# A change to a kernel

A Trainium2 kernel in Tile. Each change is traced through the code before it is run; then its result is given, and at the end why.

## The inputs

From the reference program:

~~~python
D_MODEL = 2048
BATCH = 1
SEQ = 256
DEPTH = 1
CHUNK = 64
N_MIXERS = 2
EPS = 1e-6
GLA_HEADS = 4
GLA_KEY_WIDTH = D_MODEL // 2
GLA_VAL_WIDTH = D_MODEL
GLA_DK = GLA_KEY_WIDTH // GLA_HEADS
GLA_DV = GLA_VAL_WIDTH // GLA_HEADS
GLA_GATE_RANK = 16
GLA_GATE_TEMP = 16.0
GLA_IN_WIDTH = 2 * GLA_KEY_WIDTH + 2 * GLA_VAL_WIDTH + GLA_GATE_RANK
S5_WIDTH = D_MODEL // 2
S5_GROUP = 16
S5_GROUPS = S5_WIDTH // S5_GROUP
S5_STATE = 64
S5_DT_MIN = 1e-3
S5_DT_MAX = 1e-1
S5_EIG_CLIP = -1e-4
MLP_HIDDEN = 4 * D_MODEL
N_HEADS = 8
HEAD_DIM = 128
ATTN_W = N_HEADS * HEAD_DIM
MOBA_BLOCK = 256
MOBA_TOPK = 3
MOBA_QCHUNK = 64
N_BUCKETS = 32
MAX_DISTANCE = 128
LRU_W = D_MODEL // 2
LRU_BLOCKS = 8
LRU_BW = LRU_W // LRU_BLOCKS
LRU_CONV = 4
LRU_C = 8.0
SC_W = D_MODEL // 2
SC_CONV = 3
D_FF = 4 * D_MODEL
N_BRANCH = 3
IN_SPLITS = (ATTN_W, ATTN_W, ATTN_W, LRU_W, LRU_W, SC_W, SC_W, SC_W, N_BRANCH * D_MODEL)
N_IN = sum(IN_SPLITS)
_drawn_inputs = setup_inputs
def setup_inputs(seed=0):
    out = dict(first_inputs(seed))
    for name, value in second_inputs(seed + 1).items():
        if name != "x":
            out[name + "_2"] = value
    return out
def setup_inputs(seed=0):
    import zlib
    import numpy as np
    out = dict(_drawn_inputs(seed))
    spreads = {}
    factors = {'gla_o_norm': 5.062,
     'mlp_norm': 2.989,
     'norm_mix_g_2': 2.793,
     'gate_b_2': 8.0,
     'rel_table_2': 6.578,
     'lru_ba_2': 64.0,
     'lru_bx_2': 28.693,
     'norm_mlp_g_2': 11.793,
     'final_g_2': 7.798,
     'lru_conv_b_2': 7.747}
    for name, (base, spread) in spreads.items():
        noise = np.random.default_rng([zlib.crc32(name.encode()), seed]).standard_normal(out[name].shape)
        drawn = base * np.exp(spread * noise) if base else spread * noise
        out[name] = __import__('jax').numpy.asarray(drawn.astype(out[name].dtype))
    for name, factor in factors.items():
        out[name] = (out[name] * factor).astype(out[name].dtype)
    return out
~~~

## The kernel

This version passes the check below. Parts that the changes do not touch are left out, as marked.

~~~python
import math
from contextlib import ExitStack
import numpy as np
import concourse.bass as bass
from concourse import mybir
from concourse.masks import make_identity
F32 = mybir.dt.float32
F32R = mybir.dt.float32r
AF = mybir.ActivationFunctionType
ALU = mybir.AluOpType
AX = mybir.AxisListType
D = 2048
S = 256
KB = 512
EPS = 1e-6
LOOK = 3
RAW = 3
BUDGET = 1
WARM = 8
NSLOT = 26
class Job:
    def __init__(self, w, kts, act, ev, key, need=None, pre=None, swap=False):
        self.w, self.kts, self.act, self.ev, self.key, self.swap = w, kts, act, ev, key, swap
        self.need = need or (lambda kt: ())
        self.pre = pre
def two_blocks(tc, A, out):
    nc = tc.nc
    es = ExitStack()
    with es:
        cp = es.enter_context(tc.tile_pool(name="cp", bufs=1))
        rawp = es.enter_context(tc.tile_pool(name="rawp", bufs=RAW))
        whp = es.enter_context(tc.tile_pool(name="whp", bufs=LOOK + 1))
        slp = es.enter_context(tc.tile_pool(name="slp", bufs=NSLOT))
        t2p = es.enter_context(tc.tile_pool(name="t2p", bufs=5))
        t1p = es.enter_context(tc.tile_pool(name="t1p", bufs=6))
        smp = es.enter_context(tc.tile_pool(name="smp", bufs=24))
        ps = es.enter_context(tc.tile_pool(name="ps", bufs=2, space=bass.MemoryType.PSUM))
        dr = es.enter_context(tc.tile_pool(name="dr", bufs=1, space=bass.MemoryType.DRAM))
        es.enter_context(tc.manual_schedule())
        V, ACT, PE, POOL = nc.vector, nc.scalar, nc.tensor, nc.gpsimd
        def slot(shape, dt=F32, name="s"):
            return slp.tile(shape, dt, name=name, tag="s")
        def t2(name="t2", shape=(128, 512)):
            return t2p.tile(list(shape), F32, name=name, tag="t2")
        def t1(name="t1"):
            return t1p.tile([128, 256], F32, name=name, tag="t1")
        def sm(n, name="sm"):
            return smp.tile([128, n], F32, name=name, tag="sm")
        def tpt(shape, name="tp"):
            return ps.tile(shape, F32, name=name, tag="tp", bufs=2)
        def flat(ap):
            return ap.rearrange("p a b -> p (a b)")
        active, gens = [], {}
        turn = {"now": None, "held": None}
        def start(key, gen):
            rec = [gen, None, False, key]
            gens[key] = rec
            active.append(rec)
            return rec
        def advance(rec):
            outer, turn["now"] = turn["now"], rec
            try:
                rec[1] = next(rec[0]) or 0
            except StopIteration:
                rec[2] = True
                active.remove(rec)
            turn["now"] = outer
        def done(key):
            return key in gens and gens[key][2]
        def tick():
            ready = []
            for rec in list(active):
                w = rec[1]
                if rec[2]:
                    continue
                if w is None:
                    advance(rec)
                elif isinstance(w, tuple):
                    if done(w):
                        ready.append(rec)
                elif w > 0:
                    rec[1] -= 1
                else:
                    ready.append(rec)
            for rec in ready[:BUDGET if len(active) < 5 else BUDGET + 1]:
                if not rec[2]:
                    advance(rec)
        def drain(key):
            rec = gens[key]
            while not rec[2]:
                if isinstance(rec[1], tuple):
                    drain(rec[1])
                advance(rec)
        xres = cp.tile([128, 2, D], F32, name="xres")
        cst = cp.tile([128, 128], F32, name="cst")
        ident = cst
        cols = cp.tile([128, 164], F32, name="cols")
        colA, colB = cols[:, 0:48], cols[:, 48:164]
        ones = cp.tile([128, 128], F32, name="ones")
        chm = cp.tile([128, 256], F32, name="chm")
        Dch = cp.tile([128, 8, 4], F32, name="Dch")
        hb2 = cp.tile([128, 16], F32, name="hb2")
        sp2 = cp.tile([128, 8], F32, name="sp2")
        offB = {n: sum(k for _, k in VEC_B[:i]) for i, (n, _) in enumerate(VEC_B)}
        def bc(n, kt):
            o = offB[n] + kt
            return colB[:, o:o + 1]
# ... lines 108 to 111 left out
        def plan():
            for j in jobs:
                first = len(halves)
                for g in range(0, len(j.kts), 4):
                    ks = j.kts[g:g + 4]
                    ci = len(chunks)
                    chunks.append((j, ks))
                    for h in range(0, 4, 2):
                        halves.append([j, ci, h, ks[h:h + 2], False, False])
                halves[first][4] = True
                halves[-1][5] = True
        def dma_chunk(pieces=1, between=None):
            ci = st["dma"]
# ... lines 125 to 128 left out
            raw = rawp.tile([128, 4, KB], F32, name="raw")
# ... lines 130 to 137 left out
        def split_half(hooks=(None, None)):
# ... lines 139 to 142 left out
            j, ci, h = halves[s][:3]
            while st["dma"] <= ci:
                dma_chunk()
            src = raws[ci][:, h:h + 2, :]
            wh = whp.tile([128, 2, KB], F32R, name="wh")
            wl = whp.tile([128, 2, KB], F32R, name="wl")
            whs[s] = (wh, wl)
            if ci == 0:
                for i in range(2):
# ... lines 152 to 154 left out
                    V.tensor_tensor(wl[:, i], src[:, i], wh[:, i].bitcast(F32), op=ALU.subtract)
            else:
                ACT.activation(flat(wh), flat(src), AF.Copy)
                V.tensor_tensor(flat(wl), flat(src), flat(wh.bitcast(F32)), op=ALU.subtract)
            if h == 2:
                del raws[ci]
                while st["dma"] < min(ci + RAW + 1, len(chunks)) and not st["hold"]:
                    dma_chunk()
        def mm(o, l, r, a, b):
            PE.matmul(o, l, r, start=a, stop=b)
        def swapped(s, acc, x, wh, wl, first, last):
            def long(n, i):
                mm(acc[n], wh[:, i, n * 128:(n + 1) * 128], flat(x[i]), first and i == 0, last and i == 1)
            def short(n, i):
                mm(acc[n][:, 0:256], wl[:, i, n * 128:(n + 1) * 128], x[i][:, 0, :], False, False)
# ... lines 170 to 172 left out
            elif first:
                order = [(f, n + m, i) for n in (0, 2) for f in (long, short) for m in range(2) for i in range(2)]
            else:
                order = [(f, n, i) for f in ((long, short) if s % 2 == 0 else (short, long)) for n, i in both]
            for f, n, i in order:
                f(n, i)
        def products(s, j, acc, x, wh, wl, first, last, toks=(0, 1)):
            if j.swap:
                swapped(s, acc, x, wh, wl, first, last)
            else:
                for i in range(2):
                    a, b = first and i == 0, last and i == 1
                    for t in toks:
                        xh = x[i][:, 0, t * 128:(t + 1) * 128]
                        xl = x[i][:, 1, t * 128:(t + 1) * 128]
                        mm(acc[t], xh, wh[:, i], a, False)
                        mm(acc[t], xh, wl[:, i], False, False)
                        mm(acc[t], xl, wh[:, i], False, b)
        def run():
            acc = None
            for s in range(len(halves)):
                j, ci, h, ks, is_first, is_last = halves[s]
                for k in ks:
                    for key in j.need(k):
                        drain(key)
                if is_first:
                    if j.pre:
                        j.pre()
                    acc = [ps.tile([128, KB], F32, name="acc", tag="acc", bufs=6) for _ in range(4 if j.swap else 2)]
                look = min(LOOK, 1 + s // 3)
                while st["split"] <= min(s + look, len(halves) - 1):
                    split_half()
                if s == len(halves) - 4:
                    for t in range(2):
                        j.ev.early(t)
                        for q in range(s, s + 4):
                            x = [j.act(k) for k in halves[q][3]]
                            if not halves[q][5]:
                                products(q, j, acc, x, *whs[q], False, q == s + 2, (t,))
                                continue
                            j.ev.most(acc, t)
                            wh, wl = whs[q]
                            for h in range(2):
                                c = slice(h * 256, (h + 1) * 256)
                                o = ps.tile([128, KB], F32, name="acc", tag="acc", bufs=6)[:, c]
                                products(q, j, [o, o], x, wh[:, :, c], wl[:, :, c], True, True, (t,))
                                j.ev.part(o, t, h)
                        j.ev.scale(t)
# ... lines 221 to 223 left out
                if is_last:
                    start(j.key, j.ev(acc))
                tick()
            while active:
                tick()
        def pair_transpose(src, pr, name="tp"):
            tp = tpt([128, 2, 256], name)
            for i in range(2):
                for t in range(2):
                    PE.transpose(tp[:, i, t * 128:(t + 1) * 128], src(t, 2 * pr + i), ident)
            return tp
        def act_tile(name):
            return slot([128, 2, 2, 256], F32R, name)
        def split_pair(dst, src, mul=None):
            h, l = dst[:, :, 0, :], dst[:, :, 1, :]
            if mul is None:
                ACT.activation(h, src, AF.Copy)
                V.tensor_tensor(l, src, h.bitcast(F32), op=ALU.subtract)
            else:
                ACT.activation(h, src, AF.Copy, scale=mul)
                V.scalar_tensor_tensor(l, src, mul, h.bitcast(F32), op0=ALU.mult, op1=ALU.subtract)
        def split_cols(dst, src, cols):
            for i in range(2):
                split_one(dst, src, i, cols[i])
        def split_one(dst, src, i, col):
            h, l = dst[:, i, 0, :], dst[:, i, 1, :]
            ACT.activation(h, src[:, i, :], AF.Copy, scale=col)
            V.scalar_tensor_tensor(l, src[:, i, :], col, h.bitcast(F32), op0=ALU.mult, op1=ALU.subtract)
        def split_any(d, src, pr, cols, mul):
            if cols is None:
                split_pair(d, src, mul)
            else:
                split_cols(d, src, cols[2 * pr:2 * pr + 2])
        def g_moves(full, turned):
            while turn["held"] is not None and turn["held"] is not turn["now"]:
                yield turn["held"][3]
            turn["held"] = turn["now"]
            blk = t2p.tile([128, 2, 4, 4, 32], F32, name="blk", tag="blk", bufs=1)
            for t in range(2):
                V.transpose(blk[:, t].rearrange("p f q c -> p (f q c)"), full(t))
            to = turned.rearrange("p f (t q c) -> p f t q c", t=2, q=4)
            fr = blk.rearrange("p t f q c -> p f t q c")
            for a in range(4):
                yield 0
                for z in range(4):
                    o, i = to[32 * z:32 * z + 32, :, :, a, :], fr[32 * a:32 * a + 32, :, :, z, :]
                    if z % 2:
                        ACT.activation(o, i, AF.Copy)
                    else:
                        V.tensor_copy(o, i)
            turn["held"] = None
        def g_turn(full, name, b, cols, mul, rest=1):
            turned = slot([128, 4, 256], F32, "turned")
            yield from g_moves(full, turned)
            for pr in range(2):
                if rest or not pr:
                    yield 0
                d = T[name, 2 * b + pr] = act_tile("a")
                split_any(d, turned[:, 2 * pr:2 * pr + 2, :], pr, cols, mul)
        def g_split(full, name, b, cols=None, mul=None):
            if b < (2 if name == "o1" else 3):
                yield from g_turn(full, name, b, cols, mul)
                return
            def src(t, i):
                return full(t)[:, i * 128:(i + 1) * 128]
# ... lines 289 to 291 left out
            for pr in range(2):
                d = T[name, 2 * b + pr] = act_tile("a")
                split_any(d, tps[pr], pr, cols, mul)
                if pr == 0:
                    yield 0
        def g_sum(acc, dst):
            for n in range(4):
                r = t1("right")
                ACT.activation(r, acc[n][:, 256:512], AF.Copy)
                V.tensor_tensor(dst[:, n, :], acc[n][:, 0:256], r, op=ALU.add)
        def g_rows_cols(acc, dst, cols=None):
            rows = []
            for t in range(2):
                y = t2("rows")
                if cols is None:
                    ACT.activation(y, acc[t], AF.Copy)
                elif t == 0:
                    ACT.activation(y, acc[t], AF.Copy, scale=cols[:, t:t + 1])
                else:
                    V.tensor_scalar(y, acc[t], cols[:, t:t + 1], None, op0=ALU.mult)
                rows.append(y)
            yield 0
            yield from g_moves(lambda t: rows[t], dst)
        def over4(ap):
            return ap[:, None, :].to_broadcast([128, 4, 256])
        def g_bcast(dst, cols):
            dgs = []
            for t in range(2):
                dg = t1("diag")[:, 0:128]
                V.tensor_scalar(dg, ident, cols[:, t:t + 1], None, op0=ALU.mult)
                dgs.append(dg)
            yield 1
            tp = tpt([128, 256], "rb")
            for t in range(2):
                mm(tp[:, t * 128:(t + 1) * 128], ones, dgs[t], True, True)
            yield 0
            V.tensor_copy(dst, tp)
# ... lines 329 to 341 left out
        def xblk(t, b):
            return xres[:, t, b * KB:(b + 1) * KB]
        def xsub(t, b, i):
            return xres[:, t, b * KB + i * 128:b * KB + (i + 1) * 128]
        def sumsq(ss, t, b):
            junk = t2("junk")
            ACT.activation(junk, xblk(t, b), AF.Square, accum_out=ss[:, t, b:b + 1])
        def total(dst, ss):
            V.tensor_reduce(dst, ss, axis=AX.X, op=ALU.add)
        T = {}
        def keep(name, n):
            T[name] = cp.tile([128, n], F32, name=name)
            return T[name]
        def stats(name):
            T[name] = cp.tile([128, 2, 4], F32, name=name)
            return T[name]
# ... lines 358 to 360 left out
        def load_x(b):
            nc.sync.dma_start(xres[:, :, b * KB:(b + 1) * KB], xd[:, :, b * KB:(b + 1) * KB])
        def load_xt(b, k0=0, k1=4, q=nc.sync):
            if b < 2 and k0 == 0:
                T["xt", b] = slot([128, 4, 256], F32, "xt")
            elif b >= 2:
                T["xt", b] = T["xt", b - 2]
            q.dma_start(T["xt", b][:, k0:k1, :], xtd[:, 4 * b + k0:4 * b + k1, :])
        def prep_xt(b):
            for pr in range(2):
                d = T["x1", 2 * b + pr] = act_tile("a")
                for i in range(2):
                    split_one(d, T["xt", b][:, 2 * pr:2 * pr + 2, :], i, colA[:, 4 * b + 2 * pr + i:4 * b + 2 * pr + i + 1])
                    yield 0
        def prep_x(name, b, cols):
            yield from g_split(lambda t: xblk(t, b), name, b, cols=cols)
        def acts(name):
            return lambda k: T[name, k // 2][:, k % 2]
        def x_need(name):
            return lambda k: ((name, k // 4),) if k >= 4 else ()
        rs1 = keep("rs1", 2)
        rs1h = keep("rs1h", 2)
        R1 = keep("R1", 256)
        R1q = keep("R1q", 256)
        def g_rs1():
# ... lines 386 to 398 left out
            V.tensor_scalar(rs1h, rs1, 0.5, None, op0=ALU.mult)
            yield from g_bcast(R1, rs1)
            V.tensor_scalar(R1q, R1, 1.0 / 16.0, None, op0=ALU.mult)
        def ev_q(hf):
            def f(acc):
                q = T["qT", hf] = slot([128, 4, 256], F32, "qT")
                if hf:
                    yield from g_rows_cols(acc, q)
                else:
                    g_sum(acc, q)
                yield ("rs1",)
                V.tensor_tensor(q, q, over4(R1q), op=ALU.mult)
            return f
        def pre_glow():
            wgl = T["wgl"] = t1p.tile([128, 16, 16], F32, name="wgl", tag="t1")
            wgu = T["wgu"] = slot([96, 1024], F32, "wgu")
            nc.sync.dma_start(wgl, w_in[:, 6144:6160].rearrange("(k p) n -> p k n", p=128))
            for i in range(6):
                nc.sync.dma_start(wgu[16 * i:16 * i + 16, :], A["gla_w_gate_up"][0])
            start(("glow",), g_glow())
        def g_glow():
# ... lines 420 to 446 left out
            E = T["E"] = [slot([128, 4, 256], F32, "E") for _ in range(2)]
            U = [slot([128, 4, 256], F32, "U") for _ in range(2)]
# ... lines 449 to 485 left out
            for hf in range(2):
                V.tensor_tensor(E[hf], E[hf], over4(R1), op=ALU.mult)
                yield 0
        def ev_k(hf):
            def f(acc):
                k = T["kT", hf] = slot([128, 4, 256], F32, "kT")
                yield from g_rows_cols(acc, k)
                yield ("glow",)
                V.tensor_tensor(k, k, T["E"][hf], op=ALU.mult)
            return f
        def ev_v(h):
            def f(acc):
                T["v", h] = slot([128, 2, KB], F32, "v")
                ACT.activation(T["v", h][:, 0, :], acc[0], AF.Copy, scale=rs1[:, 0:1])
                V.tensor_scalar(T["v", h][:, 1, :], acc[1], rs1[:, 1:2], None, op0=ALU.mult)
                start(("head", h), g_head(h))
                yield 0
            return f
        def g_head(h):
# ... lines 505 to 509 left out
            P = t2("P", (128, 384))
# ... lines 511 to 513 left out
            for c in (3, 2, 1, 0):
                r0 = 64 * (c % 2)
                base = 0 if c < 2 else 128
                o = sc[r0:r0 + 64, base + 64 * c:base + 256]
                for i in range(2):
                    mm(o, kT[:, k0 + i, 64 * c:64 * c + 64], qc[i][:, 64 * c:256], i == 0, i == 1)
                if c:
# ... lines 521 to 524 left out
                    qc = [nq[:, i, :] for i in range(2)]
                yield 1 if c else 0
            V.tensor_copy(P[0:64, 0:384], sc[0:64, 0:384])
            V.tensor_copy(P[64:128, 64:256], sc[64:128, 64:256])
# ... lines 529 to 534 left out
            for t in range(2):
                po = tpt([128, KB], "po")
                mm(po, P[:, t * 128:(t + 1) * 128], v[:, 0, :], True, t == 0)
                if t == 1:
                    mm(po, P[:, 256:384], v[:, 1, :], False, True)
                junk = t2("junk")
                ACT.activation(junk, po, AF.Square, accum_out=so[:, t:t + 1])
# ... lines 542 to 547 left out
        def ev_r(h):
            def f(acc):
                drain(("head", h))
                oh, cc = T["oh", h], T[f"cc{h}"]
                gt = []
                for t in range(2):
                    th = t2("th")
                    ACT.activation(th, acc[t], AF.Tanh, scale=rs1h[:, t:t + 1])
                    V.scalar_tensor_tensor(oh[:, t, :], th, 1.0, oh[:, t, :], op0=ALU.add, op1=ALU.mult)
                    V.scalar_tensor_tensor(oh[:, t, :], acc[t], cc[:, t:t + 1], oh[:, t, :], op0=ALU.mult, op1=ALU.mult)
                yield 1
                yield from g_split(lambda t: oh[:, t, :], "o1", h,
                                   cols=[bc("o_norm", i) for i in range(4)])
            return f
        def norm_tail(ss, n, name, cols):
            for t in range(2):
                sumsq(ss, t, n)
            yield 0
            yield from prep_x(name, n, cols)
        def finish_norm(key, ss, names):
            def g():
                tot = sm(2, "tot")
                total(tot, ss)
                rsqrt(names[0], tot, D, "n")
                V.tensor_tensor(names[1], names[0], names[0], op=ALU.mult)
                yield 0
            start(key, g())
        def ev_out1(n):
            def f(acc):
                for t in range(2):
                    V.tensor_tensor(xblk(t, n), acc[t], xblk(t, n), op=ALU.add)
                yield 0
                yield from norm_tail(T["ss2"], n, "x2", [bc("mlp_norm", 4 * n + i) for i in range(4)])
                if n == 3:
                    finish_norm("rs2", T["ss2"], (T["rs2"], T["rs2q"]))
            return f
        def job(w, c0, nk, act, ev, key, need=None, pre=None, swap=False):
            jobs.append(Job(w[:, c0:c0 + KB], list(range(nk)), act, ev, key, need, pre, swap))
        X1 = acts("x1")
        nx1 = x_need("x1")
        job(w_in, 0, 16, X1, ev_q(0), ("q", 0), nx1, swap=True)
        job(w_in, KB, 16, X1, ev_q(1), ("q", 1), pre=pre_glow)
        for hf in range(2):
            job(w_in, 1024 + hf * KB, 16, X1, ev_k(hf), ("k", hf))
        for h in range(4):
            job(w_in, 2048 + h * KB, 16, X1, ev_v(h), ("v", h))
        for h in range(4):
            job(w_in, 4096 + h * KB, 16, X1, ev_r(h), ("r", h))
        for n in range(4):
            job(A["gla_w_out"][0], n * KB, 16, acts("o1"), ev_out1(n), ("out1", n), lambda k: (("r", k // 4),))
        stats("ss2"), keep("rs2", 2), keep("rs2q", 2)
        def mlp(tag, w_up, w_down, xname, xkeys, rskey, rsq, ev_last):
            for hf in range(2):
                for jn in range(8):
                    def ev(acc, hf=hf, jn=jn):
                        ys = []
                        for t in range(2):
                            y = t2("up")
                            ACT.activation(y, acc[t], AF.Relu)
                            V.tensor_tensor(y, y, acc[t], op=ALU.mult)
                            ys.append(y)
                        yield 0
                        yield from g_turn(lambda t: ys[t], (tag, hf), jn, None, None, 0)
                    job(w_up, hf * 4096 + jn * KB, 16, acts(xname), ev, (tag + "up", hf, jn),
                        (lambda k: ((xkeys, k // 4),)) if hf == 0 and jn == 0 else None)
                for n in range(4):
                    def lhs(k, hf=hf):
                        return T[(tag, hf), k // 2][:, k % 2]
                    if hf == 0:
                        def ev(acc, n=n):
                            drain(rskey)
                            for t in range(2):
                                V.scalar_tensor_tensor(xblk(t, n), acc[t], rsq[:, t:t + 1], xblk(t, n), op0=ALU.mult, op1=ALU.add)
                            yield 0
                    else:
                        ev = ev_last(n)
                    job(w_down[hf * 4096:(hf + 1) * 4096, :], n * KB, 32, lhs, ev, (tag + "dn", hf, n),
                        (lambda k, hf=hf: ((tag + "up", hf, k // 4),)) if n == 0 else None,
                        pre=pre_dn.get((tag, hf, n)))
        def bcast(dst, ap, n):
            POOL.dma_start(dst, bass.AP(tensor=ap.tensor, offset=ap.offset, ap=[[0, 128], [1, n]]))
        pre_dn = {}
        def pre_fn():
            T["fn"] = [slot([128, 1024], F32, "fn") for _ in range(2)]
            for i in range(2):
                bcast(T["fn"][i], A["final_norm"][i * 1024:(i + 1) * 1024], 1024)
        pre_dn["m1", 1, 0] = pre_fn
        stats("ss3"), stats("ss4"), keep("r1", 2), keep("r12", 2), keep("r12s", 2), keep("r12q", 2)
        T["R12"] = R1
        def g_r12():
            tot, tot2, r2 = sm(2, "tot3"), sm(2, "tot4"), sm(2, "r2")
            r1 = T["r1"]
            total(tot, T["ss3"])
            total(tot2, T["ss4"])
            rsqrt(r1, tot, D, "r1")
            V.tensor_tensor(tot2, tot2, r1, op=ALU.mult)
            V.tensor_tensor(tot2, tot2, r1, op=ALU.mult)
            rsqrt(r2, tot2, D, "r2")
            V.tensor_tensor(T["r12"], r1, r2, op=ALU.mult)
            V.tensor_scalar(T["r12q"], T["r12"], float(128 ** -0.5), None, op0=ALU.mult)
            V.tensor_tensor(T["r12s"], T["r12"], T["r12"], op=ALU.mult)
            yield from g_bcast(T["R12"], T["r12"])
        def ev_last1(n):
            def f(acc):
                for t in range(2):
                    V.scalar_tensor_tensor(xblk(t, n), acc[t], T["rs2q"][:, t:t + 1], xblk(t, n), op0=ALU.mult, op1=ALU.add)
                for t in range(2):
                    sumsq(T["ss3"], t, n)
                    V.tensor_tensor(xblk(t, n), xblk(t, n), T["fn"][n // 2][:, (n % 2) * KB:(n % 2 + 1) * KB], op=ALU.mult)
                yield 0
                yield from norm_tail(T["ss4"], n, "x3", [bc("norm_mix", 4 * n + i) for i in range(4)])
                if n == 3:
                    start(("r12",), g_r12())
            return f
        mlp("m1", A["mlp_w_up"][0], A["mlp_w_down"][0], "x2", "out1", "rs2", T["rs2q"], ev_last1)
        w2 = A["w_in_2"][0]
        X3 = acts("x3")
        r12 = T["r12"]
        def scol(j, kt):
            o = 16 + 8 * j + kt
            return colA[:, o:o + 1]
        def rows_scaled(acc, name, dst=None):
            drain(("r12",))
            d = dst if dst is not None else slot([128, 2, KB], F32, name)
            for t in range(2):
                ACT.activation(d[:, t, :], acc[t], AF.Copy, scale=r12[:, t:t + 1])
            return d
        def ev_cols(name, scale):
            def f(acc):
                drain(("r12",))
                d = T[name] = slot([128, 4, 256], F32, "col")
                yield from g_rows_cols(acc, d, T[scale])
            return f
        def ev_sx(b):
            def f(acc):
                bs, cx = T["sb", b], T["sc", b]
                xs = slot([128, 4, 256], F32, "xs")
                g_sum(acc, xs)
                yield ("sc", b)
                yield ("sb", b)
                V.tensor_tensor(flat(cx), flat(cx), flat(xs), op=ALU.mult)
                yield 0
                for c in range(4):
                    kt = 4 * b + c
                    y, u = xs[:, c, :], cx[:, c, :]
                    V.tensor_scalar(y, u, scol(2, kt), None, op0=ALU.mult)
                    V.scalar_tensor_tensor(y[:, 1:], u[:, 0:255], scol(1, kt), y[:, 1:], op0=ALU.mult, op1=ALU.add)
                    V.scalar_tensor_tensor(y[:, 2:], u[:, 0:254], scol(0, kt), y[:, 2:], op0=ALU.mult, op1=ALU.add)
                    V.tensor_tensor(y, y, bs[:, c, :], op=ALU.mult)
                    yield 0
                for p in range(2):
                    d = T["yc", 2 * b + p] = act_tile("yc")
                    ACT.activation(d[:, :, 0, :], xs[:, 2 * p:2 * p + 2, :], AF.Copy)
                yield 0
                for p in range(2):
                    d = T["yc", 2 * b + p]
                    V.tensor_tensor(d[:, :, 1, :], xs[:, 2 * p:2 * p + 2, :], d[:, :, 0, :].bitcast(F32), op=ALU.subtract)
            return f
        def pre_lru():
            T["wa"] = slot([128, 8, 128], F32, "wa")
            T["wx"] = slot([128, 8, 128], F32, "wx")
            POOL.dma_start(T["wa"], A["lru_wa_2"][0].rearrange("g i j -> i g j"))
            POOL.dma_start(T["wx"], A["lru_wx_2"][0].rearrange("g i j -> i g j"))
        def g_lruconst():
            V.tensor_scalar(hb2[:, 0:8], colB[:, offB["ba"]:offB["ba"] + 8], 0.5, None, op0=ALU.mult)
            V.tensor_scalar(hb2[:, 8:16], colB[:, offB["bx"]:offB["bx"] + 8], 0.5, None, op0=ALU.mult)
            lam = colB[:, offB["lam"]:offB["lam"] + 8]
            e, s, q, p = sm(8, "le"), sm(8, "ls"), sm(8, "lq"), sm(8, "lp")
            ACT.activation(e, lam, AF.Abs)
            ACT.activation(e, e, AF.Exp, scale=-1.0)
            yield 0
            V.tensor_scalar(s, e, 2.0, None, op0=ALU.add)
            V.reciprocal(s, s)
            V.tensor_tensor(s, s, e, op=ALU.mult)
            V.tensor_tensor(q, s, s, op=ALU.mult)
            V.tensor_scalar(p, q, 2.0 / 17.0, 2.0 / 15.0, op0=ALU.mult, op1=ALU.add)
            for c in (13, 11, 9, 7, 5, 3, 1):
                V.tensor_tensor(p, p, q, op=ALU.mult)
                V.tensor_scalar(p, p, 2.0 / c, None, op0=ALU.add)
                if c % 4 == 1:
                    yield 0
            V.tensor_tensor(p, p, s, op=ALU.mult)
            V.tensor_scalar(q, lam, -1.0, 0.0, op0=ALU.mult, op1=ALU.max)
            V.tensor_tensor(p, p, q, op=ALU.add)
            V.tensor_scalar(sp2, p, 2.0, None, op0=ALU.mult)
            yield 0
        def ev_xr(b):
            def f(acc):
                xs = slot([128, 4, 256], F32, "xs")
                g_sum(acc, xs)
                yield ("r12",)
                V.tensor_tensor(xs, xs, over4(T["R12"]), op=ALU.mult)
                xc = T["xc", b] = slot([128, 4, 256], F32, "xc")
                for c in range(4):
                    kt = 4 * b + c
                    u, y = xs[:, c, :], xc[:, c, :]
                    V.tensor_scalar(y, u, bc("cw3", kt), bc("cb", kt), op0=ALU.mult, op1=ALU.add)
                    for d in (1, 2, 3):
                        V.scalar_tensor_tensor(y[:, d:], u[:, 0:256 - d], bc(f"cw{3 - d}", kt), y[:, d:],
                                               op0=ALU.mult, op1=ALU.add)
                    yield 0
                yield ("lc",)
                tq = T["tq", b] = slot([128, 4, 256], F32, "tq")
                iv = T["iv", b] = slot([128, 4, 256], F32, "iv")
                for c in range(4):
                    kt = 4 * b + c
                    g = tpt([128, 2, 256], "gate")
                    mm(g[:, 0, :], T["wa"][:, kt, :], xc[:, c, :], True, True)
                    mm(g[:, 1, :], T["wx"][:, kt, :], xc[:, c, :], True, True)
                    yield 0
                    tr, ti = t1("tr"), t1("ti")
                    ACT.activation(tr, g[:, 0, :], AF.Tanh, scale=0.5, bias=hb2[:, kt:kt + 1])
                    ACT.activation(ti, g[:, 1, :], AF.Tanh, scale=0.5, bias=hb2[:, 8 + kt:9 + kt])
                    ACT.activation(tq[:, c, :], tr, AF.Tanh, scale=sp2[:, kt:kt + 1], bias=sp2[:, kt:kt + 1])
                    yield 0
                    V.scalar_tensor_tensor(xc[:, c, :], ti, 1.0, xc[:, c, :], op0=ALU.add, op1=ALU.mult)
                    V.tensor_scalar(tr, tq[:, c, :], 1.0, None, op0=ALU.add)
                    V.reciprocal(iv[:, c, :], tr)
                    yield 0
                yield 0
                ACT.activation(flat(tq), flat(tq), AF.Sqrt)
                yield 0
                for c in range(4):
                    V.tensor_tensor(tq[:, c, :], tq[:, c, :], iv[:, c, :], op=ALU.mult)
                    V.tensor_tensor(tq[:, c, :], tq[:, c, :], xc[:, c, :], op=ALU.mult)
                    V.tensor_scalar(iv[:, c, :], iv[:, c, :], 2.0, -1.0, op0=ALU.mult, op1=ALU.add)
                    V.tensor_tensor_scan(xc[:, c, :], iv[:, c, :], tq[:, c, :], 0.0, op0=ALU.mult, op1=ALU.add)
                    yield 0
            return f
        def ev_gr(b):
            def f(acc):
                gs = slot([128, 4, 256], F32, "gs")
                g_sum(acc, gs)
                yield ("r12",)
                V.tensor_tensor(gs, gs, over4(T["R12"]), op=ALU.mult)
                yield 0
                th = slot([128, 4, 256], F32, "gth")
                ACT.activation(flat(th), flat(gs), AF.Square)
                yield 0
                V.tensor_scalar(flat(th), flat(th), 0.044715, 1.0, op0=ALU.mult, op1=ALU.add)
                V.tensor_tensor(flat(th), flat(th), flat(gs), op=ALU.mult)
                yield 0
                ACT.activation(flat(th), flat(th), AF.Tanh, scale=float(math.sqrt(2.0 / math.pi)))
                yield 0
                V.scalar_tensor_tensor(flat(gs), flat(th), 1.0, flat(gs), op0=ALU.add, op1=ALU.mult)
                yield ("xr", b)
                xc = T["xc", b]
                V.scalar_tensor_tensor(flat(gs), flat(gs), 0.5, flat(xc), op0=ALU.mult, op1=ALU.mult)
                yield 0
                for p in range(2):
                    d = T["yl", 2 * b + p] = act_tile("yl")
                    ACT.activation(d[:, :, 0, :], gs[:, 2 * p:2 * p + 2, :], AF.Copy)
                yield 0
                for p in range(2):
                    d = T["yl", 2 * b + p]
                    V.tensor_tensor(d[:, :, 1, :], gs[:, 2 * p:2 * p + 2, :], d[:, :, 0, :].bitcast(F32), op=ALU.subtract)
            return f
        def gate_jobs(w_o, gcol, gi, j, ylhs, yneed, first, last):
            key = (gi, j)
            def pre():
                T["gb", key] = t2p.tile([128, KB], F32, name="gb", tag="gb", bufs=2)
                bcast(T["gb", key], A["gate_b_2"][0, gcol + j * KB:gcol + (j + 1) * KB], KB)
            def ev_g(acc):
                drain(("r12",))
                th = []
                for t in range(2):
                    z = t2("gz")
                    V.scalar_tensor_tensor(z, acc[t], r12[:, t:t + 1], T["gb", key], op0=ALU.mult, op1=ALU.add)
                    th.append(z)
                T["th", key] = th
                yield 0
                for t in range(2):
                    ACT.activation(th[t], th[t], AF.Tanh, scale=0.5)
            def ev_y(acc):
                drain(("g", key))
                th = T["th", key]
                if first:
                    T["m", j] = slot([128, 2, KB], F32, "m")
                m = T["m", j]
                for t in range(2):
                    if first:
                        V.scalar_tensor_tensor(m[:, t, :], th[t], 1.0, acc[t], op0=ALU.add, op1=ALU.mult)
                    else:
                        V.scalar_tensor_tensor(th[t], th[t], 1.0, acc[t], op0=ALU.add, op1=ALU.mult)
                        V.tensor_tensor(m[:, t, :], m[:, t, :], th[t], op=ALU.add)
                if last:
                    yield 1
                    yield from g_split(lambda t: m[:, t, :], "mt", j, mul=0.5)
                else:
                    yield 0
            job(w2, 8192 + gcol + j * KB, 16, X3, ev_g, ("g", key), pre=pre)
            job(w_o, j * KB, 8, ylhs, ev_y, ("y", key), yneed)
        def pre_bias():
            rt = sm(8, "rt")[0:32, :]
# ... lines 842 to 844 left out
            def g():
                yield 2
                tb = tpt([128, 384], "tb")
                mm(tb[0:8, :], rt, oh, True, True)
                row = t2("brow", (8, 384))
                V.tensor_copy(row[:, 0:256], tb[0:8, 0:256])
                V.memset(row[:, 256:384], -3.0e38)
                scr = dr.tile([8, 384], F32, name="scr")
                scr2 = dr.tile([128, 3072], F32, name="scr2")
# ... lines 854 to 858 left out
        def pre_tz():
            drain(("bias",))
            T["tz"] = []
            scr = T["scr"]
            for p in range(4):
                z = slot([128, 2, 384], F32, "tz")
                o = scr.offset + 2 * p * 384
                POOL.dma_start(z[:, :, 0:128], bass.AP(tensor=scr.tensor, offset=o + 255, ap=[[3071, 128], [384, 2], [1, 128]]))
                POOL.dma_start(z[:, :, 128:384], bass.AP(tensor=scr.tensor, offset=o + 127, ap=[[3071, 128], [384, 2], [1, 256]]))
                T["tz"].append(z)
        def ev_av(b):
            def f(acc):
                v = rows_scaled(acc, "av")
                T["av", b] = v
                T["ya", 2 * b], T["ya", 2 * b + 1] = act_tile("ya"), act_tile("ya")
                for i in range(4):
                    start(("att", 4 * b + i), g_att(4 * b + i))
                yield 0
            return f
        def g_att(h):
# ... lines 879 to 886 left out
            s = tpt([128, KB], "as")
            mm(s[:, 0:128], qT[:, i, 0:128], kT[:, i, 0:128], True, True)
            mm(s[:, 128:384], qT[:, i, 128:256], kT[:, i, 0:256], True, True)
            yield 0
            p = t2("ap", (128, 384))
# ... lines 892 to 904 left out
                PE.transpose(tp[:, c * 128:(c + 1) * 128], p[:, (0, 128, 256)[c]:(128, 256, 384)[c]], ident)
            pt = t2("pt", (128, 384))
            yield 0
            ACT.activation(pt, tp, AF.Copy)
            yield 0
            o = tpt([128, 256], "ao")
            hs = slice(i * 128, (i + 1) * 128)
            mm(o[:, 0:256], v[:, 0, hs], pt[:, 0:256], True, False)
            mm(o[:, 128:256], v[:, 1, hs], pt[:, 256:384], False, True)
            yield 0
            ACT.activation(d[:, 0, :], o, AF.Copy)
            V.tensor_tensor(d[:, 1, :], o, d[:, 0, :].bitcast(F32), op=ALU.subtract)
        def need3(k):
            return (("m1dn", 1, k // 4),)
        for b in range(2):
            job(w2, 5120 + b * KB, 16, X3, ev_cols(("sb", b), "r12"), ("sb", b), need3 if b == 0 else None,
                pre=pre_bias if b == 0 else lambda: start(("lc",), g_lruconst()))
            job(w2, 6144 + b * KB, 16, X3, ev_cols(("sc", b), "r12s"), ("sc", b))
            job(w2, 7168 + b * KB, 16, X3, ev_sx(b), ("sx", b), pre=pre_lru if b else None, swap=True)
        for b in range(2):
            job(w2, 3072 + b * KB, 16, X3, ev_xr(b), ("xr", b), swap=True)
            job(w2, 4096 + b * KB, 16, X3, ev_gr(b), ("gr", b), swap=True)
        for j in range(4):
            gate_jobs(A["w_sc_o_2"][0], 4096, "c", j, acts("yc"), lambda k: (("sx", k // 4),), True, False)
        for b in range(2):
            job(w2, 0 + b * KB, 16, X3, ev_cols(("aq", b), "r12q"), ("aq", b), pre=pre_tz if b == 0 else None)
            job(w2, 1024 + b * KB, 16, X3, ev_cols(("ak", b), "r12"), ("ak", b))
            job(w2, 2048 + b * KB, 16, X3, ev_av(b), ("av", b))
        for j in range(4):
            gate_jobs(A["w_lru_o_2"][0], 2048, "b", j, acts("yl"), lambda k: (("xr", k // 4), ("gr", k // 4)), False, False)
        for j in range(4):
            gate_jobs(A["w_attn_o_2"][0], 0, "a", j, acts("ya"),
                      lambda k: (("av", k // 4), ("att", k)), False, True)
        stats("ss5"), keep("rs5", 2), keep("rs5q", 2)
        def ev_out2(n):
            def f(acc):
                for t in range(2):
                    V.scalar_tensor_tensor(xblk(t, n), xblk(t, n), T["r1"][:, t:t + 1], acc[t], op0=ALU.mult, op1=ALU.add)
                yield 0
                yield from norm_tail(T["ss5"], n, "x5", [bc("norm_mlp", 4 * n + i) for i in range(4)])
                if n == 3:
                    finish_norm("rs5", T["ss5"], (T["rs5"], T["rs5q"]))
            return f
        for n in range(4):
            job(A["w_out_2"][0], n * KB, 16, acts("mt"), ev_out2(n), ("out2", n), lambda k: (("y", ("a", k // 4)),))
        def pre_fg():
            T["fg"] = [slot([128, 1024], F32, "fg") for _ in range(2)]
            for i in range(2):
                bcast(T["fg"][i], A["final_g_2"][i * 1024:(i + 1) * 1024], 1024)
# ... lines 954 to 956 left out
        def ev_last2(n):
            def fgb():
                return T["fg"][n // 2][:, (n % 2) * KB:(n % 2 + 1) * KB]
            def add(acc, t):
                V.scalar_tensor_tensor(xblk(t, n), acc[t], T["rs5q"][:, t:t + 1], xblk(t, n), op0=ALU.mult, op1=ALU.add)
            def f(acc):
                for t in range(2):
                    add(acc, t)
                yield 0
                for t in range(2):
                    sumsq(T["ss6"], t, n)
                yield 0
                for t in range(2):
                    V.tensor_tensor(xblk(t, n), xblk(t, n), fgb(), op=ALU.mult)
            def early(t):
                pre = T["pre6", t] = sm(1, "pre6")
                total(pre, T["ss6"][:, t, 0:3])
                V.tensor_scalar(pre, pre, 1.0 / D, EPS, op0=ALU.mult, op1=ALU.add)
            def most(acc, t):
                V.scalar_tensor_tensor(xblk(t, n), acc[t], T["rs5q"][:, t:t + 1], xblk(t, n), op0=ALU.mult, op1=ALU.add)
            def part(o, t, h):
# ... lines 978 to 983 left out
                if h:
                    xg = T["xg", t] = t1("xg")
                    for i in range(2):
                        pre = T["pre6", t]
                        v = T["pre6", t] = sm(1, "v6")
                        V.scalar_tensor_tensor(v, T["sq6", t, i], 1.0 / D, pre, op0=ALU.mult, op1=ALU.add)
                        if i == 0:
                            V.tensor_tensor(xg, x, fgb()[:, 256:512], op=ALU.mult)
# ... lines 992 to 1013 left out
        ACT.activation(sp2[:, 0:1], ones[:, 0:1], AF.Copy)
        dma_chunk(4, between=lambda p: load_xt(0, p + 1, p + 2) if p in (1, 2) else None)
        load_xt(1, 0, 2)
        dma_chunk(2, between=lambda p: load_xt(1, 2, 4) if p == 0 else None)
        V.memset(chm, 1.0)
        V.memset(chm.rearrange("p (c s) -> p c s", s=64)[:, :, 0:1], 0.0)
        warm = tpt([128, 128], "warm")
        for i in range(WARM):
            mm(warm, ones, ones, True, True)
        for p in range(2):
            T["x1", p] = act_tile("a")
        def first(k):
            split_one(T["x1", k // 2], T["xt", 0][:, k - k % 2:k - k % 2 + 2, :], k % 2, colA[:, k:k + 1])
        st["hold"] = True
        split_half((lambda: first(0), lambda: first(1)))
        split_half((lambda: first(2), lambda: first(3)))
# ... lines 1030 to 1032 left out
        for b in range(1, 4):
            def late(b=b):
                if b > 1:
                    yield 2 * b - 3
                yield from prep_xt(b)
                if b == 1:
                    load_xt(3)
# ... lines 1040 to 1042 left out
_INS = ["x", "gla_norm", "gla_w_in", "gla_w_gate_up", "gla_b_gate", "gla_o_norm", "gla_w_out", "mlp_norm",
# ... lines 1044 to 1047 left out
VEC_B = [("mlp_norm", 16), ("o_norm", 4), ("norm_mix", 16), ("norm_mlp", 16), ("cw0", 8), ("cw1", 8), ("cw2", 8),
         ("cw3", 8), ("cb", 8), ("ba", 8), ("bx", 8), ("lam", 8)]
VECS = ["gla_norm", "sc_conv_w_2", "gla_b_gate", "mlp_norm", "gla_o_norm", "norm_mix_g_2", "norm_mlp_g_2",
        "lru_conv_w_2", "lru_conv_b_2", "lru_ba_2", "lru_bx_2", "lru_lambda_2"]
def laid_out(host):
    cols = [host[n].reshape(-1, 128).T for n in VECS]
    return {"x_t": np.ascontiguousarray(host["x"][0].T), "c_cols": np.ascontiguousarray(np.concatenate(cols, axis=1))}
def constants():
    onehot = np.zeros((32, 384), np.float32)
    for i in range(256):
        n = 255 - i
        b = n if n < 16 else min(31, 16 + int(math.log(n / 16) / math.log(8) * 16 + 1e-9))
        onehot[b, i] = 1.0
    return {"c_onehot": onehot}
def kernel(**inputs):
    import concourse.bacc as _bacc
    import concourse.tile as _tile
    from concourse.bass_utils import run_bass_kernel_spmd as _run
    nc = _bacc.Bacc("TRN2", target_bir_lowering=False, num_devices=1)
    arrays, aps = {}, {}
    host = {n: np.ascontiguousarray(inputs[n]) for n in _INS}
    host.update(laid_out(host))
    host.update(constants())
    host = {n: a for n, a in host.items() if n not in VECS}
    for n, a in host.items():
        arrays[f"in_{n}"] = a
        aps[n] = nc.dram_tensor(f"in_{n}", a.shape, mybir.dt.from_np(a.dtype), kind="ExternalInput").ap()
    out = nc.dram_tensor("out_0", (1, S, D), F32, kind="ExternalOutput").ap()
# ... lines 1076 to 1080 left out
~~~

## The check

Each version is built for the chip and then run in the instruction-level simulator with its race detector on. The run must end, and the outputs must be finite and agree with the reference within bounds. A version can fail by a data race, a semaphore race, a deadlock, NaN or inf, wrong values, a read of memory that it has not written, or a refusal by the build. The simulator fills memory that was never written with NaN and refuses most reads of bytes that still belong to an earlier tile. Tile gives a tile its slot at its first write; tiles of one tag take their slots in the order in which the code first writes them, while other ready work may be reordered; a deadlock over slots is found when the kernel is built.

## Change 1, to the kernel above

~~~diff
--- before.py
+++ after.py
@@ -65,7 +65,10 @@
                 rec[2] = True
                 active.remove(rec)
             turn["now"] = outer
+        MOVE = ("move",)
         def done(key):
+            if key == MOVE:
+                return turn["held"] is None
             return key in gens and gens[key][2]
         def tick():
             ready = []
@@ -86,6 +89,13 @@
                 if not rec[2]:
                     advance(rec)
         def drain(key):
+            if key == MOVE:
+                while turn["held"] is not None:
+                    r = turn["held"]
+                    if isinstance(r[1], tuple):
+                        drain(r[1])
+                    advance(r)
+                return
             rec = gens[key]
             while not rec[2]:
                 if isinstance(rec[1], tuple):
@@ -256,7 +266,7 @@
                 split_cols(d, src, cols[2 * pr:2 * pr + 2])
         def g_moves(full, turned):
             while turn["held"] is not None and turn["held"] is not turn["now"]:
-                yield turn["held"][3]
+                yield MOVE
             turn["held"] = turn["now"]
             blk = t2p.tile([128, 2, 4, 4, 32], F32, name="blk", tag="blk", bufs=1)
             for t in range(2):
@@ -633,7 +643,6 @@
                 bcast(T["fn"][i], A["final_norm"][i * 1024:(i + 1) * 1024], 1024)
         pre_dn["m1", 1, 0] = pre_fn
         stats("ss3"), stats("ss4"), keep("r1", 2), keep("r12", 2), keep("r12s", 2), keep("r12q", 2)
-        T["R12"] = R1
         def g_r12():
             tot, tot2, r2 = sm(2, "tot3"), sm(2, "tot4"), sm(2, "r2")
             r1 = T["r1"]
@@ -646,7 +655,7 @@
             V.tensor_tensor(T["r12"], r1, r2, op=ALU.mult)
             V.tensor_scalar(T["r12q"], T["r12"], float(128 ** -0.5), None, op0=ALU.mult)
             V.tensor_tensor(T["r12s"], T["r12"], T["r12"], op=ALU.mult)
-            yield from g_bcast(T["R12"], T["r12"])
+            yield 0
         def ev_last1(n):
             def f(acc):
                 for t in range(2):
@@ -733,10 +742,10 @@
             yield 0
         def ev_xr(b):
             def f(acc):
+                drain(("r12",))
                 xs = slot([128, 4, 256], F32, "xs")
-                g_sum(acc, xs)
-                yield ("r12",)
-                V.tensor_tensor(xs, xs, over4(T["R12"]), op=ALU.mult)
+                yield from g_rows_cols(acc, xs, r12)
+                yield 0
                 xc = T["xc", b] = slot([128, 4, 256], F32, "xc")
                 for c in range(4):
                     kt = 4 * b + c
@@ -776,10 +785,9 @@
             return f
         def ev_gr(b):
             def f(acc):
+                drain(("r12",))
                 gs = slot([128, 4, 256], F32, "gs")
-                g_sum(acc, gs)
-                yield ("r12",)
-                V.tensor_tensor(gs, gs, over4(T["R12"]), op=ALU.mult)
+                yield from g_rows_cols(acc, gs, r12)
                 yield 0
                 th = slot([128, 4, 256], F32, "gth")
                 ACT.activation(flat(th), flat(gs), AF.Square)
@@ -922,8 +930,8 @@
             job(w2, 6144 + b * KB, 16, X3, ev_cols(("sc", b), "r12s"), ("sc", b))
             job(w2, 7168 + b * KB, 16, X3, ev_sx(b), ("sx", b), pre=pre_lru if b else None, swap=True)
         for b in range(2):
-            job(w2, 3072 + b * KB, 16, X3, ev_xr(b), ("xr", b), swap=True)
-            job(w2, 4096 + b * KB, 16, X3, ev_gr(b), ("gr", b), swap=True)
+            job(w2, 3072 + b * KB, 16, X3, ev_xr(b), ("xr", b))
+            job(w2, 4096 + b * KB, 16, X3, ev_gr(b), ("gr", b))
         for j in range(4):
             gate_jobs(A["w_sc_o_2"][0], 4096, "c", j, acts("yc"), lambda k: (("sx", k // 4),), True, False)
         for b in range(2):
~~~

### Trace

1. The hunks, in order.
 - `MOVE` and `done`: a new key, true when `turn["held"]` is None.
 - `drain`: for `MOVE`, it advances the holder until it lets go.
 - `g_moves`: a waiter yields `MOVE` instead of the holder's own key. This concerns tag "blk", `bufs=1`.
 - `T["R12"] = R1` is removed, and `g_r12` ends in `yield 0` instead of `g_bcast`. That drops two "t1" diagonals, one "tp" bank and a write of `R1`.
 - `ev_xr` and `ev_gr`: `drain(("r12",))`, then `g_rows_cols(acc, ..., r12)` replaces `g_sum` and the multiply by `T["R12"]`. They stop using "t1" and start using "t2" (5 buffers) and "blk".
 - Jobs xr and gr lose `swap=True`. `acc` becomes 2 banks of [128,512] instead of 4, and `products` takes the row form.

2. Does the lock work? A waiter in `tick` is ready when `held` is None. If two are ready, the first one advanced takes the lock, and the second finds `held` set and yields `MOVE` again. In `drain(MOVE)`, `r` is the holder. Inside `g_moves` it yields only 0 and calls no drain, so it is never re-entered while running, and `turn["held"] = None` ends the loop. `rec[1]` may hold `MOVE`, a non-empty tuple, so `or 0` leaves it intact. The next `blk` is written only after the last piece moves of the previous one have been issued. The lock is sound.

3. Who still reads `T["R12"]`? The printed readers were `ev_xr` and `ev_gr`, and both reads are gone. `T["r12"]` is written in `g_r12`. Each evacuation drains `("r12",)` before its first read, and that key was registered by `ev_last1(3)`, which sb0's need has already drained. No missing producer appears.

4. Are the values right? Row form gives `acc[t]` as tokens by 512 columns, with `xh*wh`, `xh*wl` and `xl*wh`, as in the other unswapped jobs. `g_rows_cols` scales row t by `r12[:, t:t+1]`, one value per token, which equals the former multiply along the token axis of the turned tile. `start` is on the first product of each bank. The operands are PSUM to SBUF on ScalarE and VectorE, with one PSUM tensor each, which is legal. The arithmetic closes.

5. How long do the new row tiles live? `g_rows_cols` writes two "t2" tiles in a generator's first advance, then yields 0. Their only readers are the two `V.transpose` instructions of the second advance. The old `g_sum` finished with the accumulators in the first advance and held no "t2". The question is how many generators sit between their first and second advance at once.

6. The rule in `tick`: a record with `w is None` is advanced at once. Of the ready ones only `ready[:BUDGET]`, the oldest one, goes on while fewer than 5 are active. A job with 16 k-tiles has 8 halves, hence 8 ticks, and starts its generator just before the last tick. Count ticks from 1 at sb0's first half.
 - `ev_cols` needs 6 advances: rows, transposes, then four rounds of moves, the last one ending it.
 - sb0 starts at 8 and ends about 13. sc0 starts at 16 and ends at 21.
 - sx0 starts at 24 with 8 more advances, 25 to 32.
 - `lc` has six further advances, 33 to 38. sb1 (started at 32) runs 39 to 43.
 - sc1 (started at 40) runs 44 to 48. sx1 (started at 48) runs 49 to 56.
 The bias generator's tail is partly left out. It starts first and can only push these later, apart from its effect on the active count.

7. xr0 starts at tick 56, with its rows written. Its transposes come at 57, and its moves end at 61, reaching the added `yield 0`. The convolution takes 62 to 65, and `yield ("lc",)` is reached at 66. The gate loop has three advances per c: 67 to 78. The bare `yield 0` is 79 and the Sqrt advance is 80. Four scan advances follow, 81 to 84, and the generator ends at 85.

8. Meanwhile gr0 starts at tick 64. It writes two "t2" rows and becomes ready, but xr0 is older in `active` and takes every single-budget tick. xr1 starts at 72 and writes two more rows. Four "t2" tiles are now live and unread.

9. At tick 80 gr1 starts. The active records are xr0, gr0, xr1 and gr1: four, so the budget stays 1. The first loop of `tick` advances gr1 at once. Its row t=0 takes the fifth buffer through `ACT.activation`. Its row t=1, `V.tensor_scalar(y, acc[t], ...)`, is a sixth live tile, and `t2p` has `bufs=5`.

10. Can anything free a buffer before that write? Releasing gr0's rows needs gr0's `V.transpose`, emitted in its second advance, which comes only after xr0 ends at 85. xr1's rows come later still. No `need` or `pre` on xr1 or gr1 drains gr0, and `drain(("r12",))` finds that record already done. So the VectorE write waits for a buffer whose readers stand behind it in VectorE's own stream. The page "VectorE: DVE Perf Modes" in the Trainium skill treats the engine's instructions as one sequence, and "TensorE: Matmul & The Clock Gate" calls the VectorE queue strict FIFO. The block is entered under `tc.manual_schedule()`, which by its name keeps code order. Were ready transposes allowed ahead of the blocked write, the cycle would dissolve. That is the remaining doubt.

11. How wide is the margin? The xr0 tail would have to be about 6 ticks shorter, or five records would have to be active, for gr0 to transpose before tick 80. Any earlier backlog makes xr0 later. With bias long finished, nothing printed adds a fifth record.

12. Do PSUM and slots add another fault? The "acc" tag now takes 2 of 6 buffers per job instead of 4, so pressure falls. `xs` and `gs` are first written later than before, at the moves. The "s" total depends on lines left out and is not needed.

13. Weighing: the lock, the scales and the removed broadcast hold. The row tiles of gr0, xr1 and gr1 need six "t2" buffers where five exist, and the sixth writer precedes every release on VectorE. The forecast is a slot deadlock, expected to be found when the kernel is built.

Verdict before the run: it deadlocks (chance of passing: 17 in 100).

### Result

The version deadlocked.

~~~text
DeadlockException: Deadlock detected!
Tile gb_10595 (needed by I-10596, InstDMACopy from kernel.py::638) is waiting for a slot of tag 'gb' (without tag= or offset=, a tile's tag is its name) of pool 't2p' (bufs=2); all of that tag's slots are held by gb_10081, gb_10339.
Tile rows_10078 (needed by I-10079, InstTensorScalarPtr from kernel.py::321) is waiting for a slot of tag 't2' of pool 't2p' (bufs=5); all of that tag's slots are held by rows_10076, rows_9736, rows_9738, rows_9908, rows_9910.
Tile raw_10089 (needed by I-10090, InstDMACopy from kernel.py::145) is waiting for a slot of tag 'raw' (without tag= or offset=, a tile's tag is its name) of pool 'rawp' (bufs=3); all of that tag's slots are held by raw_10003, raw_10045, raw_9963.
Tile wh_10169 (needed by I-10171, InstActivation from kernel.py::167) is waiting for a slot of tag 'wh' (without tag= or offset=, a tile's tag is its name) of pool 'whp' (bufs=4); all of that tag's slots are held by wh_10085, wh_10107, wh_10127, wh_10149.
If the tiles on a line above must be live at the same time, raise bufs= for their tag or give some of them another tag.
  line 1084, in kernel: with _tile.TileContext(nc) as tc:
~~~

## Trying a fix

Step 9 found this: rows_10078 is gr1's t=1 row, written at kernel.py::321. The "t2" holders rows_9736 and rows_9738 are gr0's, rows_9908 and rows_9910 xr1's, rows_10076 gr1's t=0. Repair: gr0 must finish before gr1 writes rows; four then suffice.

~~~diff
--- before.py
+++ after.py
@@ -787,4 +787,6 @@
             def f(acc):
                 drain(("r12",))
+                if b:
+                    drain(("gr", 0))
                 gs = slot([128, 4, 256], F32, "gs")
                 yield from g_rows_cols(acc, gs, r12)
~~~

At tick 80, gr0 is drained through its wait on xr0, releasing its rows. xr1 plus gr1 then hold four "t2" tiles. By the step count xr1 transposes at 81, so gr1's rows and each pair of "gz" tiles also total four until gr1 transposes near 110. The drain issues xr0's tail in one block, but its "s" readers precede later writers. Left-out lines and later backlog leave the remaining risk. Chance of passing: 77 in 100.

The patched version passed the check.

The run confirms that finishing gr0 before gr1 writes its rows removes the deadlock; it was not run on a chip. The tick counts after 80 stay a recount. The change stays whole and the fault is cured, but the drain also finishes xr0 and gr0, giving up their interleaving with later ticks.

## Why change 1 failed

The deciding rule is slot count against program order: where each engine keeps the order of the code, as the message shows here, a write that needs a slot cannot wait for readers that the code issues later on the same engine. It comes from the code and the message. Before the change `g_sum` read the accumulators in the first advance and held no "t2", so `ev_xr` and `ev_gr` could start behind a slow generator without parking row tiles.

On a chip. The build stops while the instructions are being ordered, so no program exists and nothing reaches a chip.

The trace in hindsight. Steps 8 and 9 decided it, and they hold.

Step 1 is false at "They stop using "t1"": `ev_xr` still takes `t1("tr")` and `t1("ti")` in its gate loop. Step 11 is false at "about 6 ticks shorter": gr0's second advance falls at tick 86 and would have to come by 79, which is 7 earlier. Neither touches the outcome.

Step 10 rested partly on a guess, that `tc.manual_schedule()` "by its name keeps code order". The result settles that doubt here, since the ready transposes did not get ahead. The bias tail in step 6 is left out. The patched version passed, so no second fault showed behind the first.

To carry over. When an evacuation in a budgeted generator scheme moves from reading in its first advance to parking tiles for a later one, count how many such generators can start while the oldest still runs, and compare their parked tiles with the tag's `bufs`.
